# A change to a kernel

A Trainium2 kernel in raw Bass. Each change is traced through the code before it is run; then its result is given, and at the end why.

## The inputs

From the reference program:

~~~python
D_MODEL = 1024
BATCH = 1
SEQ = 256
DEPTH = 2
HEAD_DIM = 64
ATTN_SCALE = HEAD_DIM ** -0.5
ROPE_THETA = 10000.0
Q_BLOCK = 128
NEG_INF = -1e30
NORM_EPS = 1e-6
A_HEADS = D_MODEL // (4 * HEAD_DIM)
A_KV_HEADS = max(1, A_HEADS // 2)
A_WINDOW = 128
B_HEADS = D_MODEL // (4 * HEAD_DIM)
B_KV_HEADS = 1
CMP_STRIDE = 16
CMP_LEN = 2 * CMP_STRIDE
CMP_HIDDEN = 4 * HEAD_DIM
SLC_LEN = 64
SLC_TOPK = 16
NSA_WINDOW = 512
SLC_FORCED_SCORE = 1e9
C_HEAD_DIM = 128
C_HEADS = D_MODEL // (2 * C_HEAD_DIM)
CONV_WIDTH = 4
GDN_CHUNK = 64
D_FF_RAW = -(-8 * D_MODEL // 3)
D_FF = -(-D_FF_RAW // 256) * 256
A_Q = A_HEADS * HEAD_DIM
A_KV = A_KV_HEADS * HEAD_DIM
B_Q = B_HEADS * HEAD_DIM
B_KV = B_KV_HEADS * HEAD_DIM
B_GATES = 3 * B_HEADS
C_QK = C_HEADS * C_HEAD_DIM
MIX_WIDTH = A_Q + B_Q + C_QK
IN_SPLITS = (A_Q, A_KV, A_KV, B_Q, B_KV, B_KV, B_KV, B_KV, B_KV, B_KV, B_GATES, 3 * C_QK, C_QK, C_HEADS, C_HEADS)
IN_WIDTH = sum(IN_SPLITS)
N_HEADS = 16
A_HEADS_2 = 8
def setup_inputs(seed=0):
    out = dict(first_inputs(seed))
    for name, value in second_inputs(seed + 1).items():
        if name != "x":
            out[name + "_2"] = value
    return out
def setup_inputs(seed=0):
    import zlib
    import numpy as np
    out = dict(_drawn_inputs(seed))
    spreads = {}
    factors = {'attn_sinks': 5.828,
     'cmp_pe_k': 8.0,
     'cmp_pe_v': 3.861,
     'idx_k_norm_2': 3.211,
     'ffn_norm_2': 2.752,
     'conv_b_2': 2.769,
     'final_norm_2': 2.835}
    for name, (base, spread) in spreads.items():
        noise = np.random.default_rng([zlib.crc32(name.encode()), seed]).standard_normal(out[name].shape)
        drawn = base * np.exp(spread * noise) if base else spread * noise
        out[name] = jnp.asarray(drawn.astype(out[name].dtype))
    for name, factor in factors.items():
        out[name] = (out[name] * factor).astype(out[name].dtype)
    return out
~~~

## The kernel

This version passes the check below. Parts that the changes do not touch are left out, as marked.

~~~python
import concourse.bass as bass
from concourse import mybir
from contextlib import ExitStack
F32 = mybir.dt.float32
F32R = mybir.dt.float32r
ALU = mybir.AluOpType
ACT = mybir.ActivationFunctionType
AX = mybir.AxisListType
P = 128
S = 256
QT = S // P
D = 1024
KT = D // P
# ... lines 14 to 18 left out
CH = 512
HALF = KT * CH // 2
# ... lines 21 to 23 left out
ADA_FIRST = 2 * D // CH
SLOTS = 3
# ... lines 26 to 49 left out
CNW = 2782
# ... lines 51 to 53 left out
        self.eng, self.sem, self.n = eng, sem, 0
# ... lines 55 to 62 left out
def hybrid_then_mixture(nc, xT, c, vec1, vec2, consts, dist, table, ada, w_mix, w_tok, w_cmp, w_out, w_gu, w_dn,
# ... lines 64 to 66 left out
    halves = []
    count = dict(chunk=0, event=0, tile=0)
# ... lines 69 to 122 left out
    def halves_before(m):
        return 6 * (m // ADA_L) + m % ADA_L - ADA_FIRST
# ... lines 125 to 136 left out
    with ctx:
        def sb(name, shape):
            return ctx.enter_context(nc.sbuf_tensor(name, shape, F32))
        def sem(name):
            return ctx.enter_context(nc.semaphore(name))
        first_byte = (nc.sbuf_base + 31) // 32 * 32
        ring = sb("ring", [P, SLOTS, KT * CH])
# ... lines 144 to 147 left out
        sizes = dict(ring=4 * SLOTS * KT * CH, h=4 * KT * S, mix=4 * KT * S, lg=4 * DEPTH * NG * S)
# ... lines 149 to 151 left out
        cn = sb("cn", [P, CNW])
# ... lines 153 to 177 left out
        w_lo = split_part("w_lo", "ring", 0, SLOTS, KT * CH)
# ... lines 179 to 181 left out
        w_hi = split_part("w_hi", "arena", 6656, AHEAD, HALF)
# ... lines 183 to 214 left out
        cmp_part = view(5632, CH)
# ... lines 216 to 232 left out
        acc = view(18432, 2, CH)
        ada_late = view(19008, KT, CH)
# ... lines 235 to 244 left out
        bank = ctx.enter_context(nc.psum_tensor("bank", [P, 8, 512], F32))
# ... lines 246 to 255 left out
        def const(name):
            at, n = CN[name]
            return cn[:, at:at + n]
        ident = const("ident")
        upper = const("upper")
        def over(ap, n):
            return ap.rearrange("p (a m) -> p a m", a=1).to_broadcast([ap.shape[0], n, ap.shape[1]])
        def along(ap, n):
            return ap.rearrange("p (m a) -> p m a", a=1).to_broadcast([ap.shape[0], ap.shape[1], n])
# ... lines 265 to 270 stand in the diff
        slot_in = [sem(f"slot_in{s}") for s in range(SLOTS)]
        gemm_ready = sem("gemm_ready")
        gemm_freed = sem("gemm_freed")
        c_ready = sem("c_ready")
        late_sq = sem("late_sq")
        late_added = sem("late_added")
# ... lines 277 to 295 left out
        w_hi_ready = sem("w_hi_ready")
        w_lo_ready = sem("w_lo_ready")
# ... lines 298 to 368 left out
        def stage(name, us, logits_at=None):
            stages[name] = (len(units), len(units) + len(us))
            for i, U in enumerate(us):
# ... lines 372 to 375 left out
        LO, HI = slice(0, HD), slice(HD, P)
        def hybrid_units(l):
            us = []
            for qt in range(QT):
                qs, w = slice(qt * P, qt * P + P), P * (qt + 1)
                rows = [(0, LO), (1, LO), (0, HI), (1, HI)]
                us.append(dict(
                    q=[rot[r, t, qs] for t, r in rows], k=[rot[r, 2, 0:w] for _, r in rows], w=w,
                    bias=over(const("causal0") if qt == 0 else const("band1"), NG), sink=vec(l, "sink"),
# ... lines 385 to 390 left out
            for qt in range(QT):
                qs, w = slice(qt * P, qt * P + P), P * (qt + 1)
                causal = over(const("causal0") if qt == 0 else const("causal1"), NG)
                cm = const("cmp_mask")[:, qt * N_CMP:(qt + 1) * N_CMP]
                cval = const("cmp_valid")[:, qt * N_CMP:(qt + 1) * N_CMP]
# ... lines 396 to 411 left out
        def biased_units(q0, k0, v0, groups, bset, g0, sel, step=2):
            us = []
            for g in range(groups):
                for qt in range(QT):
                    qs, w = slice(qt * P, qt * P + P), P * (qt + 1)
# ... lines 417 to 444 left out
        def _(sp):
            sp.dma_start(c_in[:, :], c).then_inc(c_loaded, 16)
            def load(n, src, size):
# ... lines 448 to 450 left out
                sp.dma_start(ring[:, n % SLOTS, 0:size], src).then_inc(slot_in[n % SLOTS], 16)
            def load_phase(name, src, per_chunk, size):
# ... lines 453 to 455 left out
                for j in range(min(SLOTS, chunks)):
                    load(n0 + j, src[j], size)
                if turns > 1:
                    with sp.Fori(0, turns) as i:
                        for j in range(SLOTS):
                            sp.wait_ge(gemm_ready, i * (SLOTS * per_chunk) + e0 + per_chunk * (j + 1))
                            sp.dma_start(ring[:, (n0 + j) % SLOTS, 0:size].rearrange("p (a n) -> p a n", a=1),
                                         src[bass.ds(i * SLOTS + SLOTS + j, 1)].rearrange("a p n -> p a n"))\
                                .then_inc(slot_in[(n0 + j) % SLOTS], 16)
                    done = SLOTS * (turns + 1)
                else:
                    done = min(SLOTS, chunks)
                for j in range(done, chunks):
                    load(n0 + j, src[j], size)
            full = KT * CH
            def load_ada(m):
                load(ada_at[m], ada[m], full)
            for l in range(L1):
                if l == 0:
                    for dst, src in ((dist_sb[:, :, :], dist), (table_sb[:, :], table)):
                        sp.dma_start(dst, src).then_inc(tables_in, 16)
                    load_ada(0)
                    load_ada(1)
                    for dst, src in ((x[:, :, :], xT), (cn[:, 0:CN_FIRST], consts[:, 0:CN_FIRST]),
                                     (v1[:, :, 0:V1_FIRST], vec1[:, :, 0:V1_FIRST])):
                        sp.dma_start(dst, src).then_inc(first_in, 16)
                    for m in range(2, ADA_FIRST):
                        load_ada(m)
                m = ADA_L * l + ADA_FIRST
                for j, at in enumerate(phases[f"conv{l}"]["at"]):
                    if l == j == 0:
                        kind, value = chunk_end[at - SLOTS]
                        sp.wait_ge(acc_ready, value)
                        sp.dma_start(ring[:, at % SLOTS, 0:HALF], w_mix[0][0][:, 0:HALF]).then_inc(half_in_first, 16)
                        sp.dma_start(ring[:, at % SLOTS, HALF:2 * HALF], w_mix[0][0][:, HALF:2 * HALF])\
# ... lines 491 to 493 left out
                    if l == 0 and j == 1:
                        for dst, src in ((cn[:, CN_FIRST:CNW], consts[:, CN_FIRST:CNW]),
                                         (v1[:, :, V1_FIRST:V1W], vec1[:, :, V1_FIRST:V1W])):
                            sp.dma_start(dst, src).then_inc(consts_in, 16)
                load(phases[f"tok{l}"]["n0"], w_tok[l], KT * TOKW)
                for j, at in enumerate(phases[f"in{l}"]["at"]):
# ... lines 500 to 531 left out
        def _(pe):
# ... lines 533 to 542 left out
            def split_half(u, cols):
                n, part, size, _ = halves[u]
                hi = w_hi[:, u % AHEAD, 0:size].rearrange("p (k n) -> p k n", n=cols)
                lo = w_lo[:, n % SLOTS, part * size:(part + 1) * size].rearrange("p (k n) -> p k n", n=cols)
                return hi, lo
            def half_in(u):
                pe.wait_ge(w_lo_ready, u + 1)
# ... lines 550 to 554 left out
            def channel_tile(out, w, col, src, k0=0, ks=KT):
                (wh, wl), (xh, xl) = w, src
# ... lines 557 to 559 left out
                return last
            def normalised(first):
                def wait(k):
                    pe.wait_ge(h_ready, first + k + 1)
                return wait
# ... lines 565 to 570 stand in the diff
                        last = three(bank[:, m, 0:S], (wh[:, k, cs], wl[:, k, cs]), (xh[:, k, :], xl[:, k, :]),
                                     k == 0, k == KT - 1)
                        if k == KT - 1:
                            last.then_inc(gemm_ready, 1)
            def token_tile(out, w, lo, hi, src, qt, k0=0, ks=KT):
                (wh, wl), (xh, xl) = w, src
                qs = slice(qt * P, qt * P + P)
                for k in range(ks):
                    last = three(out, (xh[:, k0 + k, qs], xl[:, k0 + k, qs]), (wh[:, k, lo:hi], wl[:, k, lo:hi]),
                                 k0 + k == 0, k0 + k == KT - 1)
                return last
# ... lines 582 to 588 stand in the diff
                        first_tiles(w, src, ready)
                        continue
                    for m in range(2):
                        t = j + 2 * part + m
                        tile_free(name, t)
                        channel_tile(bank[:, (first_bank + t) % 4, 0:S], w, m * P, src).then_inc(gemm_ready, 1)
            def tokens_chunk(name, nn, j, first_bank=0, parts=(0, 1)):
                for part in parts:
                    u = phases[name]["u0"] + 2 * nn + part
                    half_in(u)
                    w = split_half(u, CH // 2)
                    for qt in range(QT):
                        if part == 0:
                            tile_free(name, j + qt)
                        last = token_tile(bank[:, (first_bank + j + qt) % 4, CH // 2 * part:CH // 2 * (part + 1)], w, 0, CH // 2,
# ... lines 604 to 606 left out
            def norm_sums(n):
                for k in range(KT):
# ... lines 609 to 612 left out
                            pe.wait_ge(sq_added, added.index(n) + 1)
                        else:
                            pe.wait_ge(sq_ready, sq_before[n] + k - 2)
                    elif k % 2 == 0:
                        pe.wait_ge(sq_ready, sq_before[n] + k // 2 + 1)
# ... lines 618 to 626 stand in the diff
                for k in range(KT):
                    rows = slice(32 * (k % 4), 32 * (k % 4) + 32)
                    last = nc.tensor.matmul(bank[rows, ada_bank(m), :], c_wide[:, k, :], w[:, k, :],
                                            start=k < 4, stop=k >= 4, tile_position=(0, 32 * (k % 4)))
                last.then_inc(rows_ready, 2)
            def half_dots(m, half):
# ... lines 633 to 637 left out
                w = ring[:, ada_at[m] % SLOTS, :].rearrange("p (k n) -> p k n", k=KT)
                for k in range(KT):
                    rows = slice(32 * (k % 4), 32 * (k % 4) + 32)
# ... lines 641 to 643 left out
            def modulations(m0, m1):
                for m in range(m0, m1):
                    pe.wait_ge(acc_ready, m + 1)
                    for t in range(4):
                        at = MOD_COL + 4 * m + t
                        if ada_at[m] is not None:
                            sums_m, ones = acc[:, m % 2, :], const("pick")[:, 0:1]
                        else:
                            sums_m, ones = late_sums[:, m % 2, :], const("ones")[:, 0:1]
                        last = nc.tensor.matmul(bank[:, 7, at:at + 1], sums_m[:, t * P:t * P + P], ones,
                                                start=True, stop=True)
                    last.then_inc(mod_ready, 1)
# ... lines 656 to 666 left out
                    last = nc.tensor.matmul(bank[:, U["bank"] + s // 2, (s % 2) * S:(s % 2) * S + U["w"]],
                                            U["q"][s], U["k"][s], start=True, stop=True)
# ... lines 669 to 694 left out
            def group(l, j, srcs):
# ... lines 696 to 699 left out
                for i, src in enumerate(srcs):
                    last = nc.tensor.transpose(bank[:, GROUP_BANKS[j], i * P:i * P + P], src, ident)
# ... lines 702 to 706 left out
            def rotate(l, t):
# ... lines 708 to 712 left out
                nc.tensor.matmul(bank[:, 4 + t % 2, 0:S], const("rot"), raw[:, t, :], start=True, stop=True)\
# ... lines 714 to 722 left out
            def input_columns(l, ready):
                conv_name, name, src = f"conv{l}", f"in{l}", (hi_T, h_lo)
                columns_chunk(conv_name, 0, 0, src, ready)
                columns_chunk(conv_name, 1, 4, src)
                columns_chunk(conv_name, 2, 8, src, parts=(0,))
# ... lines 728 to 730 left out
                columns_chunk(conv_name, 2, 8, src, parts=(1,))
                for qt in range(QT):
                    tile_free(f"tok{l}", qt)
                for part in range(2):
                    u = phases[f"tok{l}"]["u0"] + part
                    half_in(u)
                    for qt in range(QT):
                        last = token_tile(bank[:, qt, 0:TOKW], split_half(u, TOKW), 0, TOKW, src, qt,
# ... lines 739 to 742 left out
                columns_chunk(name, 0, 0, src, first_bank=2, parts=(0,))
                token_major(l, 2)
                columns_chunk(name, 0, 0, src, first_bank=2, parts=(1,))
                rotate(l, 0)
                rotate(l, 1)
                columns_chunk(name, 1, 4, src, first_bank=2, parts=(0,))
                rotate(l, 2)
                rotate(l, 3)
                columns_chunk(name, 1, 4, src, first_bank=2, parts=(1,))
# ... lines 752 to 756 left out
            def mixing(l):
                m = ADA_L * l + ADA_FIRST
                u0 = stages[f"hybrid{l}"][0]
                pe.wait_ge(xpe_ready, 2 * (l + 1))
                for kv in range(2):
                    nn = phases[f"cmp{l}"]["n0"] + kv
                    chunk_in(nn)
                    w = ring[:, nn % SLOTS, :].rearrange("p (k n) -> p k n", k=CMP_PAIRS)
                    for k in range(CMP_PAIRS):
                        rows = slice(32 * (k % 4), 32 * (k % 4) + 32)
# ... lines 767 to 776 left out
                for j, srcs in enumerate(lists):
                    group(l, 6 + j, srcs)
                pe.wait_ge(cmp_rows, l + 1)
                for j in range(4):
                    last = nc.tensor.matmul(bank[:, 7, 16 * j:16 * j + N_CMP], cmp_part[:, j * P:j * P + P],
                                            const("pick")[:, 0:N_CMP], start=True, stop=True)
# ... lines 783 to 799 left out
                for lv in range(LEVELS):
# ... lines 801 to 810 left out
                    if lv:
                        modulations(m + lv - 1, m + lv)
# ... lines 813 to 869 left out
            def out_half(l, half, k0, k1):
                ph = phases[f"out{l}"]
                half_in(ph["u0"] + half)
                wh, wl = split_half(ph["u0"] + half, CH // 2)
                for m in range(2):
                    cs = slice(m * P, m * P + P)
# ... lines 876 to 882 left out
            def up(name, first, m_next=None):
                ph = phases[name]
                u0, t0 = ph["u0"], ph["t0"]
                def one(j, split, free):
                    for part in range(2):
                        pe.wait_ge(w_lo_ready, split + part)
                        w = split_half(u0 + 2 * j + part, CH // 2)
# ... lines 890 to 902 left out
                if m_next:
                    turn(0, 2)
                    modulations(m_next - 1, m_next)
# ... lines 906 to 908 left out
                for j in range(SLOTS * turns, 11):
                    if m_next and j == SLOTS * turns:
                        modulations(m_next, m_next + 1)
                    one(j, u0 + 2 * j + 1, t0 + 4 * j - 3)
            def down(name, done):
                ph = phases[name]
                def part_sum(j, part):
                    u = ph["u0"] + 2 * j + part
                    half_in(u)
# ... lines 918 to 923 left out
                def next_modulation(j):
                    if name == "dn0" and j in NEXT_ADA:
# ... lines 926 to 928 left out
                        modulations(m, m + NEXT_ADA.count(j))
                pe.wait_ge(hidden_ready, done - 5)
# ... lines 931 to 933 left out
                pe.wait_ge(hidden_ready, done)
# ... lines 935 to 945 left out
            last.then_inc(tab_ready, 1)
            pe.wait_ge(c_ready, 1)
            ada_dots(0)
            ada_dots(1)
            pe.wait_ge(first_in, 16 * 3)
# ... lines 951 to 959 stand in the diff
                    pe.wait_ge(mod_read, 4)
                    norm_sums(n)
                    stream_on(4)
                pe.wait_ge(tab_copied, 2)
                m = ADA_L * l + ADA_FIRST
# ... lines 965 to 967 left out
                stream_on(4)
# ... lines 969 to 971 left out
            def woven_halves(t0, h0):
                def taken(tiles):
                    pe.wait_ge(gemm_freed, t0 + tiles)
                def columns_half(i, j):
                    half_in(h0 + i)
                    w = split_half(h0 + i, CH // 2)
# ... lines 978 to 980 left out
                def tokens_half(i, j):
                    part = i % 2
                    half_in(h0 + i)
                    w = split_half(h0 + i, CH // 2)
                    for qt in range(QT):
                        if part == 0:
                            taken(j + qt - 2)
                        last = token_tile(bank[:, WOVEN[(j + qt) % 3], CH // 2 * part:CH // 2 * (part + 1)], w, 0, CH // 2,
# ... lines 989 to 992 left out
            def out_part(l, half, k0, k1, tiles=(0, 1)):
                out = phases[f"o{l}"]
                half_in(out["u0"] + half)
                wh, wl = split_half(out["u0"] + half, CH // 2)
                for m in tiles:
# ... lines 998 to 1000 left out
                    cs = slice(m * P, m * P + P)
# ... lines 1002 to 1006 left out
            def sum_late_squares(l):
                w = (2 - l) * S
                for slot, added, squares in ((0, 5, 0), (3, 0, 7), (2, 0, 8)):
# ... lines 1010 to 1013 left out
                    last = nc.tensor.matmul(bank[:, 6, 0:w], const("ones"), late_squares[:, slot, 0:w],
                                            start=(slot == 0), stop=(slot == 2))
                last.then_inc(late_ssq, 1)
            def turn_rows(l):
                pe.wait_ge(row_ready, l + 1)
                for qt in range(QT):
                    last = nc.tensor.matmul(bank[:, 5, qt:qt + 1], rstd[0:1, qt * P:qt * P + P], const("ones")[0:1, 0:1],
# ... lines 1021 to 1033 left out
            def even_layer(first):
# ... lines 1035 to 1038 left out
                half_in(h0)
                first_tiles(split_half(h0, CH // 2), (hi_T, h_lo), normalised(first))
                sum_late_squares(0)
                columns_half(1, 2)
                for part in range(2):
                    half_in(h0 + 2 + part)
# ... lines 1045 to 1058 left out
                nc.tensor.matmul(bank[:, 6, 0:S], const("halves"), tmp[:, 0, :], start=True, stop=True)\
# ... lines 1060 to 1132 left out
            def odd_layer(first):
# ... lines 1134 to 1137 left out
                half_in(ph["u0"])
                first_tiles(split_half(ph["u0"], CH // 2), (hi_T, h_lo), normalised(first))
# ... lines 1140 to 1202 left out
            for l, woven_layer in enumerate((even_layer, odd_layer)):
                woven_layer(norm_end[n] - KT)
                norm_sums(n + 1)
                stream_on(4)
# ... lines 1207 to 1211 left out
        def _(act):
            ch = Chain(act, act_chain)
            def norm_squares(n):
                ph = phases[norm_input[n]] if norm_input[n] else None
                for j in range(4):
                    if ph:
# ... lines 1218 to 1221 left out
                        if j == 3 and n in added:
                            nc.scalar.activation(std[:, 0:1], const("eps"), ACT.Sqrt)
# ... lines 1224 to 1231 left out
                nc.scalar.activation(std[:, :], bank[:, 7, 0:S], ACT.Sqrt, bias=const("eps"), scale=1.0 / D)\
# ... lines 1233 to 1235 left out
            def norm_high(n, shift=None):
                for k in range(KT):
                    act.wait_ge(hn_ready, KT * split_norms.index(n) + k + 1)
                    if shift is None:
                        ins = nc.scalar.activation(hi_T[:, k, :], h[:, k, :], ACT.Copy)
                    else:
                        ins = nc.scalar.activation(hi_T[:, k, :], h[:, k, :], ACT.Identity, bias=shift[:, k:k + 1])
                    ins.then_inc(h_hi_ready, 1)
            def high(u, turn=None, late_now=False):
                if u >= len(halves) or (u in late and not late_now):
                    return
                n, part, size, _ = halves[u]
# ... lines 1248 to 1253 stand in the diff
                    used = halves[u - AHEAD][3]
                    act.wait_ge(gemm_ready, used if turn is None else turn * (4 * SLOTS) + used)
                nc.scalar.activation(w_hi[:, u % AHEAD, 0:size], ring[:, slot, part * size:(part + 1) * size], ACT.Copy)\
                    .then_inc(w_hi_ready, 1)
            def late_high(l, u0, u1):
                for u in range(u0, u1):
                    high(phases[f"out{l}"]["u0"] + u, late_now=True)
            def ada_rows(m):
# ... lines 1262 to 1264 left out
                nc.scalar.activation(acc[:, m % 2, :], bank[:, ada_bank(m), :], ACT.Copy).then_inc(acc_ready, 1)
            def ada_half(m, half):
# ... lines 1267 to 1269 left out
                nc.scalar.activation(acc[:, m % 2, half * S:half * S + S], bank[:, 7, 0:S], ACT.Copy)\
                    .then_inc(acc_ready if half else half_copied, 1)
            def take(name, j, dst, src, func=ACT.Copy):
                act.wait_ge(gemm_ready, phases[name]["tile_event"][j])
                nc.scalar.activation(dst, src, func).then_inc(gemm_freed, 1)
# ... lines 1275 to 1283 left out
            def copy_pt(u):
# ... lines 1285 to 1287 left out
                for kt, m in key_tiles(u):
                    last = nc.scalar.activation(pT[0:m, u % 2, kt, :], bank[0:m, 4 + kt, :], ACT.Copy)
                last.then_inc(pt_ready, 1)
            def take_conv(l, t):
                act.wait_ge(gemm_ready, phases[f"conv{l}"]["tile_event"][t])
                nc.scalar.activation(conv_in[:, t, 3:3 + S], bank[:, t % 4, 0:S], ACT.Copy)
                nc.scalar.activation(conv[:, t, :], bank[:, t % 4, 0:S], ACT.Copy,
# ... lines 1295 to 1297 left out
            def rows_of(l, part):
                for cc in range(2):
                    j, b = 2 * part + cc, 4 + cc
                    act.wait_ge(gt_ready, 15 * l + j + 1)
                    if part < 2:
# ... lines 1303 to 1306 left out
                        nc.scalar.activation(tok[:, part, GH * cc:GH * cc + GH, :], four(bank[:, b, :]), ACT.Copy)\
                            .then_inc(gt_copied, 1)
                    else:
                        for i in range(GH):
                            at = 160 + GH * cc + i
                            last = nc.scalar.activation(vb[:, GH * cc + i, :], bank[:, b, i * P:i * P + P], ACT.Copy,
                                                        scale=small[:, at:at + 1])
                        last.then_inc(gt_copied, 1)
            def input_columns(l):
# ... lines 1316 to 1351 left out
                nc.scalar.activation(small[:, 128:144], small[:, 128:144], ACT.Sqrt, bias=const("eps")).then_inc(g_fun, 1)
# ... lines 1353 to 1360 left out
            def mixing(l):
                m = ADA_L * l + ADA_FIRST
                u0 = stages[f"hybrid{l}"][0]
                def group(j, dst):
                    act.wait_ge(gt_ready, 15 * l + j + 1)
                    nc.scalar.activation(dst, four(bank[:, (j - 6) % 4, :]), ACT.Copy).then_inc(gt_copied, 1)
                act.wait_ge(gemm_ready, phases[f"cmp{l}"]["e0"] + 2)
                nc.scalar.activation(cmp_part, bank[:, 6, :], ACT.Copy).then_inc(cmp_rows, 1)
# ... lines 1369 to 1381 left out
                nc.scalar.activation(kcT[:, :], bank[:, 6, 0:N_CMP], ACT.Copy)
                nc.scalar.activation(vc[:, :], bank[0:N_CMP, 6, 64:64 + HD], ACT.Copy).then_inc(kc_ready, 1)
                for lv in range(LEVELS):
                    for half in range(2 if lv else 0):
                        act.wait_ge(t1_ready, l * 2 * LEVELS + 2 * lv + half + 1)
                        nc.scalar.activation(T1[:, 4 * half:4 * half + 4, :],
                                             four(bank[:, (2 if lv % 2 else 0) + half, :]), ACT.Copy).then_inc(t1_copied, 1)
# ... lines 1389 to 1397 left out
                for half in range(2):
                    nc.scalar.activation(U[:, 4 * half:4 * half + 4, :], four(bank[:, half, :]), ACT.Copy)
                nc.scalar.activation(wT, four(bank[:, 2, :]), ACT.Copy).then_inc(u_copied, 1)
                copy_pt(u0 + 7)
                act.wait_ge(state_ready, l + 1)
                nc.scalar.activation(st, four(bank[:, 3, :]), ACT.Copy).then_inc(state_copied, 1)
                late_high(l, 2, AHEAD)
                for cc in range(2):
# ... lines 1406 to 1412 left out
                    nc.scalar.activation(small[:, at], small[:, 144 + GH * cc:148 + GH * cc], ACT.Sqrt,
                                         bias=const("eps"), scale=1.0 / GD).then_inc(o_std, 1)
                    if cc == 0:
                        act.wait_ge(o_evac, evacs_before(stages[f"hybrid{l}"][1]))
                        nc.scalar.activation(hi_T[:, 0:4, :], mix[:, 0:4, :], ACT.Copy).then_inc(mix_hi_ready, 1)
# ... lines 1418 to 1425 left out
            def hidden_high(j):
                at = slice(2 * j, 2 * j + 2) if isinstance(j, int) else bass.ds(j * 2, 2)
                nc.scalar.activation(act_hi[:, at, :], act_T[:, at, :], ACT.Copy).then_inc(act_hi_ready, 1)
# ... lines 1429 to 1432 left out
            for a in range(2):
                nc.scalar.activation(tab_rows[:, a, :], bank[0:16, a, 0:BIAS_W], ACT.Copy).then_inc(tab_copied, 1)
# ... lines 1435 to 1477 left out
            def squares_and_high(l, n):
                u0 = phases[late_norms[l]]["u0"]
                for k in range(KT):
# ... lines 1481 to 1484 left out
                    nc.scalar.activation(hi_T[:, k, :], h[:, k, :], ACT.Copy).then_inc(h_hi_ready, 1)
# ... lines 1486 to 1501 left out
            def mix_high_woven(tiles, units_done):
                act.wait_ge(o_evac, evacs_before(units_done))
                nc.scalar.activation(mix_hi_woven[:, tiles, :], mix[:, tiles, :], ACT.Copy).then_inc(mix_hi_ready, 1)
# ... lines 1505 to 1508 left out
            def tokens_taken(name, j, at, first, half):
                for qt in range(QT):
                    act.wait_ge(gemm_ready, phases[name]["tile_event"][j + qt])
                    nc.scalar.activation(vv2[:, qt, CH * half:CH * half + CH], bank[:, WOVEN[(first + j + qt) % 3], :],
                                         ACT.Copy, scale=r_column[:, qt:qt + 1]).then_inc(gemm_freed, 1)
                high(at + AHEAD)
            def index_relu(i):
# ... lines 1516 to 1519 left out
                pair = slice(2 + 2 * (i % 2), 4 + 2 * (i % 2))
# ... lines 1521 to 1523 left out
            def even_layer():
# ... lines 1525 to 1539 left out
                nc.scalar.activation(std[:, :], bank[:, 6, 0:S], ACT.Sqrt, bias=const("eps"), scale=1.0 / HD)\
# ... lines 1541 to 1571 left out
                mix_high_woven(slice(0, 4), u0 + 4)
# ... lines 1573 to 1577 left out
                mix_high_woven(slice(4, 6), u0 + 6)
# ... lines 1579 to 1582 left out
                mix_high_woven(slice(6, KT), u0 + 8)
            def odd_layer():
# ... lines 1585 to 1611 left out
                mix_high_woven(slice(0, 4), u0 + 4)
# ... lines 1613 to 1617 left out
                mix_high_woven(slice(4, 6), u0 + 6)
                copy_pt(u0 + 7)
                mix_high_woven(slice(6, KT), u0 + 8)
            n += 1
            act.wait_ge(vec2_in, 16)
            for l, woven_layer in enumerate((even_layer, odd_layer)):
# ... lines 1624 to 1630 left out
                def value_chunk(j, turn=None):
# ... lines 1632 to 1637 left out
                    for b in range(2):
                        act.wait_ge(gemm_ready, step + ph["e0"] + 4 * j + 2 * b + 2)
                        act.wait_ge(act_ready, products)
                        for half in range(2):
                            at = 4 * j + 2 * b + half if turn is None else turn * (4 * SLOTS) + 4 * j + 2 * b + half
                            at = slice(at, at + 1) if turn is None else bass.ds(at, 1)
# ... lines 1644 to 1659 left out
        def _(dve):
# ... lines 1661 to 1668 left out
            def normalise_into(n, scale, out, sig):
                rms(n)
                for k in range(KT):
                    normalise_tile(k, scale, out, sig)
            def normalise(n, scale, shift=None):
                if n:
# ... lines 1675 to 1681 stand in the diff
                    else:
                        ins = V.scalar_tensor_tensor(out=h_lo[:, k, :], in0=h[:, k, :], scalar=shift[:, k:k + 1],
                                                     in1=hi_T[:, k, :].bitcast(F32), op0=ALU.add, op1=ALU.subtract)
                    ins.then_inc(h_ready, 1)
                    if k + NORM_AHEAD < KT:
                        normalise_tile(k + NORM_AHEAD, scale, h, hn_ready)
                if norm_input[n]:
                    low(phases[norm_input[n]]["u1"] - 1 + AHEAD)
            def low(u, turn=None, late_now=False):
                if u >= len(halves) or (u in late and not late_now):
                    return
                n, part, size, _ = halves[u]
                at = slice(part * size, (part + 1) * size)
# ... lines 1695 to 1700 stand in the diff
                    .then_inc(mix_ready, 1)
            def mix_low_woven(done, tiles):
                dve.wait_ge(mix_hi_ready, done)
                V.tensor_tensor(mix_lo[:, tiles, :], mix[:, tiles, :], mix_hi_woven[:, tiles, :].bitcast(F32), ALU.subtract)\
                    .then_inc(mix_ready, 1)
            def hidden_low(j, done):
                dve.wait_ge(act_hi_ready, done)
                at = slice(2 * j, 2 * j + 2) if isinstance(j, int) else bass.ds(j * 2, 2)
                V.tensor_tensor(act_lo[:, at, :], act_T[:, at, :], act_hi[:, at, :].bitcast(F32), ALU.subtract)\
# ... lines 1710 to 1777 left out
            def decays(l):
                dve.wait_ge(gc_ready, l + 1)
                ch(V.tensor_copy(gc, bank[:, 7, 0:NCH]))
                for i in range(NCH):
                    ch.mark(V.tensor_scalar(Dm[:, i, :], bank[:, 4 + i // 4, (i % 4) * P:(i % 4) * P + P],
                                            gc[:, i:i + 1], 0.0, ALU.subtract, ALU.min))
                for cc in range(2):
                    last = V.tensor_tensor(
                        ekd[:, 4 * cc:4 * cc + 4],
                        bank[:, 4 + cc, :].rearrange("p (a n) -> p a n", a=4)[:, :, P - 1], gc[:, 4 * cc:4 * cc + 4],
                        ALU.subtract)
# ... lines 1789 to 1798 left out
            def rope(l, t):
                dve.wait_ge(gemm_freed, phases[f"in{l}"]["t0"] + t + 1)
                dve.wait_ge(rot_ready, 6 * l + t + 1)
                ch.mark(V.tensor_tensor(tmp[:, 0, :], raw[:, t, :], const("cos"), ALU.mult))
                ch(V.tensor_tensor(tmp[:, 1, :], bank[:, 4 + t % 2, 0:S], const("sin"), ALU.mult))
                V.tensor_tensor(rot[:, t, :], tmp[:, 0, :], tmp[:, 1, :], ALU.add).then_inc(rope_done, 1)
                dve.wait_ge(rope_done, 7 * l + t + 1)
            def blocks(l):
                ch(V.memset(xpe[:, :, :, :], 0.0))
                dve.wait_ge(gemm_freed, phases[f"in{l}"]["t0"] + 8)
                for kv, pe_name in enumerate(("pe_k", "pe_v")):
                    for two, rows in enumerate((LO, HI)):
# ... lines 1811 to 1830 left out
            def input_columns(l):
                u0 = phases[f"conv{l}"]["u0"]
                def lows(i0, i1):
                    for i in range(i0, i1):
                        low(u0 + i)
# ... lines 1836 to 1864 left out
            def mixing(l):
# ... lines 1866 to 1875 left out
                V.tensor_tensor(MbT[:, 0], MT, over(const("levels")[:, 0:P], NCH), ALU.mult).then_inc(mb_ready, 1)
                recip(u0)
                logits(u0 + 1)
                for lv in range(LEVELS):
                    there = 0 if lv % 2 else 2
                    for half in range(2):
                        hs = slice(4 * half, 4 * half + 4)
                        if lv == 0:
# ... lines 1884 to 1886 left out
                            V.tensor_tensor(X[:, hs], over(ident, 4), ps, ALU.subtract)
                            V.tensor_tensor(XT[:, hs], over(ident, 4), MbT[:, 0, hs], ALU.subtract).then_inc(x_upd, 1)
                        else:
# ... lines 1890 to 1892 left out
                            if lv < LEVELS - 1:
                                ps = bank[:, there, :].rearrange("p (a n) -> p a n", a=4)
                                V.tensor_tensor(X[:, hs], X[:, hs], ps, ALU.subtract)
                            ps = bank[:, there + 1, :].rearrange("p (a n) -> p a n", a=4)
                            V.tensor_tensor(XT[:, hs], XT[:, hs], ps, ALU.subtract).then_inc(x_upd, 1)
# ... lines 1898 to 1901 left out
                    if lv >= 5:
                        low(phases[f"out{l}"]["u0"] + lv - 5, late_now=True)
# ... lines 1904 to 1906 left out
                V.tensor_tensor(U[:, GH:NCH], U[:, GH:NCH], bank[:, 0, :].rearrange("p (a n) -> p a n", a=4), ALU.subtract)\
                    .then_inc(vnew_ready, 1)
                dve.wait_ge(z_scaled, l + 1)
                for cc in range(2):
                    dve.wait_ge(o_std, 2 * l + cc + 1)
                    at = slice(152 + GH * cc, 156 + GH * cc)
# ... lines 1913 to 1919 left out
                    if cc == 0:
                        mix_low(3 * l + 1, slice(0, 4), slice(0, S))
                for cc in range(2):
                    cs = slice(cc * P, cc * P + P)
                    dve.wait_ge(mix_hi_ready, 3 * l + cc + 2)
                    V.tensor_tensor(mix_lo[:, 4:8, cs], bank[:, (3, 1)[cc], :].rearrange("p (a n) -> p a n", a=4),
                                    hi_T[:, 4:8, cs].bitcast(F32), ALU.subtract).then_inc(mix_ready, 1)
                low(phases[f"out{l}"]["u0"] + 2, late_now=True)
            def postponed(k, gain):
                V.tensor_scalar(h[:, k, :], x[:, k, :], gain[:, k:k + 1], None, ALU.mult).then_inc(hn_ready, 1)
            def postponed_low(n, k):
                dve.wait_ge(h_hi_ready, KT * split_norms.index(n) + k + 1)
                V.tensor_tensor(h_lo[:, k, :], h[:, k, :], hi_T[:, k, :].bitcast(F32), ALU.subtract).then_inc(h_ready, 1)
# ... lines 1933 to 1953 left out
            def late_norm(l):
# ... lines 1955 to 1963 left out
                low(phases["first"]["u0"] + AHEAD)
                for k in range(KT):
                    ch.mark(V.scalar_tensor_tensor(out=x[:, k, :], in0=x[:, k, :], scalar=const("final1")[:, k:k + 1],
# ... lines 1967 to 1971 left out
            def residual(name, gate, late=None):
                ph = phases[name]
                each = 2 if ph["kinds"][0] == "down" else 1
                if each == 2:
                    low(ph["u0"] + AHEAD)
                for k in range(KT):
                    if name == "dn0" and k == KT - 1:
                        dve.wait_ge(mod_ready, ADA_L + ADA_FIRST)
                        modulation(1, 0, ADA_FIRST)
# ... lines 1981 to 1999 left out
                    for u in used:
                        if u < ph["u1"] - 1 and not (each == 2 and u == ph["u0"]):
                            low(u + AHEAD)
# ... lines 2003 to 2011 left out
            def highest(qt, r0, r1):
                w = P * (qt + 1)
                mask = const("causal0") if qt == 0 else const("causal1")
# ... lines 2015 to 2036 left out
            dve.wait_ge(c_ready, 1)
            rms(0)
            n = 0
            for l in range(L1):
                if l:
# ... lines 2042 to 2048 stand in the diff
                    dve.wait_ge(mod_read, 1)
                normalise(n, gain[:, l, 0, :], mod[:, l, 0:8])
                m = ADA_L * l + ADA_FIRST
                input_columns(l)
                mixing(l)
                dve.wait_ge(mod_ready, m + 6)
                modulation(l, ADA_FIRST, ADA_L - 2)
                ch(norm_gain(l, 1))
                dve.wait_ge(w_lo_ready, phases[f"out{l}"]["u0"] + AHEAD)
# ... lines 2058 to 2060 left out
                def gate_chunk(j, turn=None):
                    step = 0 if turn is None else turn * (4 * SLOTS)
                    tiles = 0 if turn is None else turn * (2 * SLOTS)
                    for b in range(2):
# ... lines 2065 to 2067 left out
                        at = slice(at, at + 1) if turn is None else bass.ds(at, 1)
# ... lines 2069 to 2071 left out
                        low(ph["u0"] + 2 * j + b + AHEAD, turn)
# ... lines 2073 to 2082 left out
                if l == L1 - 1:
                    dve.wait_ge(vec2_in, 16)
                    ch(V.tensor_tensor(both_gains, const("final1"), vec_b(0, "norm_attn"), ALU.mult))
                residual(f"dn{l}", mod[:, l, 40:48], (0, n + 3, both_gains) if l == L1 - 1 else None)
                n += 2
            def index_sums(i):
                g, qt, w = i // QT, i % QT, P * (i % QT + 1)
                dve.wait_ge(ix_relu, i + 1)
                for s in range(NG):
                    col = wi[:, qt, NG * g + s:NG * g + s + 1]
                    src = rel[:, i % 2, s, 0:w]
                    if g == 0 and s == 0:
                        ins = V.tensor_scalar(score[:, qt, 0:w], src, col, None, ALU.mult)
                    else:
                        ins = V.scalar_tensor_tensor(out=score[:, qt, 0:w], in0=src, scalar=col,
# ... lines 2098 to 2103 left out
            def even_layer():
# ... lines 2105 to 2107 left out
                for i in range(1, 4):
                    low(h0 + i + AHEAD)
                dve.wait_ge(gemm_freed, phases["even"]["t0"])
                V.tensor_tensor(qk2[:, 24, :], qk2[:, 24, :], rstd[:, :], ALU.mult).then_inc(k_scaled, 1)
                low(h0 + 4 + AHEAD)
# ... lines 2113 to 2115 left out
                V.scalar_tensor_tensor(out=qk2[:, 24, :], in0=qk2[:, 24, :], scalar=const("knorm"), in1=r_first,
                                       op0=ALU.mult, op1=ALU.mult).then_inc(ki_ready, 1)
                low(h0 + 5 + AHEAD)
                low(h0 + 6 + AHEAD)
                index_sums(0)
                index_sums(1)
                low(h0 + 7 + AHEAD)
                index_sums(2)
                index_sums(3)
                low(h0 + 8 + AHEAD)
# ... lines 2126 to 2128 left out
                low(h0 + 9 + AHEAD)
# ... lines 2130 to 2134 left out
                low(h0 + 10 + AHEAD)
                recip(u0)
                highest(0, 4, 8)
                low(h0 + 11 + AHEAD)
# ... lines 2139 to 2142 left out
                low(h0 + 12 + AHEAD)
# ... lines 2144 to 2147 left out
                low(h0 + 13 + AHEAD)
# ... lines 2149 to 2153 left out
                low(h0 + 14 + AHEAD)
# ... lines 2155 to 2158 left out
                low(h0 + 15 + AHEAD)
# ... lines 2160 to 2162 left out
                mix_low_woven(mixed + 1, slice(0, 4))
                low(h0 + 16 + AHEAD)
                evac(u0 + 4)
                scale_keys(14, "even", 24)
                low(h0 + 17 + AHEAD)
# ... lines 2168 to 2170 left out
                mix_low_woven(mixed + 2, slice(4, 6))
# ... lines 2172 to 2175 left out
                mix_low_woven(mixed + 3, slice(6, KT))
            def odd_layer():
# ... lines 2178 to 2180 left out
                low(h0 + AHEAD)
                late_norm(1)
                scale_keys(2, "odd", 4)
                low(h0 + 1 + AHEAD)
                low(h0 + 2 + AHEAD)
                late_columns(1)
                logits(u0)
                low(h0 + 3 + AHEAD)
                logits(u0 + 1)
                recip(u0)
                low(h0 + 4 + AHEAD)
                recip(u0 + 1)
                low(h0 + 5 + AHEAD)
                evac(u0)
                scale_keys(6, "odd", 10)
                low(h0 + 6 + AHEAD)
                logits(u0 + 2)
                evac(u0 + 1)
                low(h0 + 7 + AHEAD)
# ... lines 2200 to 2202 left out
                low(h0 + 8 + AHEAD)
# ... lines 2204 to 2455 left out
~~~

## The check

Each version is built for the chip and then run in the instruction-level simulator with its race detector on. The run must end, and the outputs must be finite and agree with the reference within bounds. A version can fail by a data race, a semaphore race, a deadlock, NaN or inf, wrong values, a read of memory that it has not written, or a refusal by the build. The simulator fills memory that was never written with NaN and refuses most reads of bytes that still belong to an earlier tile.

## Change 1, to the kernel above

~~~diff
--- before.py
+++ after.py
@@ -265,6 +265,8 @@
         first_in = sem("first_in")
         consts_in = sem("consts_in")
         half_in_first = sem("half_in_first")
+        first_hi_ready = sem("first_hi_ready")
+        first_lo_ready = sem("first_lo_ready")
         tables_in = sem("tables_in")
         vec2_in = sem("vec2_in")
         c_loaded = sem("c_loaded")
@@ -565,6 +567,8 @@
             def first_tiles(w, src, ready):
                 (wh, wl), (xh, xl) = w, src
                 for k in range(KT):
+                    if k == KT // 2:
+                        half_in(0)
                     ready(k)
                     for m in range(2):
                         cs = slice(m * P, m * P + P)
@@ -582,7 +586,10 @@
             def columns_chunk(name, nn, j, src, ready=None, first_bank=0, parts=(0, 1)):
                 for part in parts:
                     u = phases[name]["u0"] + 2 * nn + part
-                    half_in(u)
+                    if u == 0:
+                        pe.wait_ge(first_lo_ready, 1)
+                    else:
+                        half_in(u)
                     w = split_half(u, CH // 2)
                     if ready and j + part == 0:
                         tile_free(name, 0)
@@ -618,9 +625,9 @@
                     last = nc.tensor.matmul(bank[:, 7, 0:S], const("ones"), h[:, k, :],
                                             start=(k == 0), stop=(k == KT - 1))
                 last.then_inc(ssq_ready, 1)
-            def stream_on(count):
+            def stream_on(count, src=cn[:, 0:CH]):
                 for _ in range(count):
-                    nc.tensor.matmul(bank[:, 6, :], const("ones"), cn[:, 0:CH], start=True, stop=True)
+                    nc.tensor.matmul(bank[:, 6, :], const("ones"), src, start=True, stop=True)
             def ada_dots(m):
                 chunk_in(ada_at[m])
                 w = ring[:, ada_at[m] % SLOTS, :].rearrange("p (k n) -> p k n", k=KT)
@@ -951,9 +958,11 @@
             norm_sums(0)
             ada_dots(2)
             pe.wait_ge(std_ready, 1)
-            modulations(0, ADA_FIRST - 1)
+            modulations(0, ADA_FIRST - 2)
+            stream_on(3, x[:, 0:2, :])
             ada_dots(ADA_FIRST - 1)
-            modulations(ADA_FIRST - 1, ADA_FIRST)
+            modulations(ADA_FIRST - 2, ADA_FIRST)
+            stream_on(4, x[:, 0:2, :])
             n = 0
             for l in range(L1):
                 if l:
@@ -1248,6 +1257,10 @@
                 slot, arrived = n % SLOTS, 16 * (n // SLOTS + 1)
                 if u == 0:
                     act.wait_ge(half_in_first, 16)
+                    for part, done in enumerate((first_hi_ready, w_hi_ready)):
+                        at = slice(part * HALF // 2, (part + 1) * HALF // 2)
+                        nc.scalar.activation(w_hi[:, 0, at], ring[:, slot, at], ACT.Copy).then_inc(done, 1)
+                    return
                 elif part == 0 or u == 1:
                     act.wait_ge(slot_in[slot], arrived if turn is None else turn * 16 + arrived)
                 if u >= AHEAD:
@@ -1675,7 +1688,11 @@
                     rms(n)
                 for k in range(NORM_AHEAD):
                     normalise_tile(k, scale, h, hn_ready)
+                if n == 0:
+                    first_low(0)
                 for k in range(KT):
+                    if n == 0 and k == 2:
+                        first_low(1)
                     dve.wait_ge(h_hi_ready, KT * split_norms.index(n) + k + 1)
                     if shift is None:
                         ins = V.tensor_tensor(h_lo[:, k, :], h[:, k, :], hi_T[:, k, :].bitcast(F32), ALU.subtract)
@@ -1695,6 +1712,11 @@
                 dve.wait_ge(w_hi_ready, u + 1 if turn is None else turn * (2 * SLOTS) + u + 1)
                 V.tensor_tensor(w_lo[:, n % SLOTS, at], ring[:, n % SLOTS, at], w_hi[:, u % AHEAD, 0:size].bitcast(F32),
                                 ALU.subtract).then_inc(w_lo_ready, 1)
+            def first_low(part):
+                at = slice(part * HALF // 2, (part + 1) * HALF // 2)
+                dve.wait_ge((first_hi_ready, w_hi_ready)[part], 1)
+                V.tensor_tensor(w_lo[:, 0, at], ring[:, 0, at], w_hi[:, 0, at].bitcast(F32), ALU.subtract)\
+                    .then_inc((first_lo_ready, w_lo_ready)[part], 1)
             def mix_low(done, tiles, cs):
                 dve.wait_ge(mix_hi_ready, done)
                 V.tensor_tensor(mix_lo[:, tiles, cs], mix[:, tiles, cs], hi_T[:, tiles, cs].bitcast(F32), ALU.subtract)\
@@ -2042,7 +2064,6 @@
                     ch(V.memset(conv_in[:, :, 0:3], 0.0))
                 if l == 0:
                     dve.wait_ge(first_in, 16 * 3)
-                    low(0)
                     dve.wait_ge(mod_ready, ADA_FIRST)
                     modulation(0, 0, ADA_FIRST)
                     norm_gain(0, 0).then_inc(mod_read, 1)
~~~

### Trace

1. The hunks in order.
 - Semaphores `first_hi_ready` and `first_lo_ready` are added.
 - `first_tiles`: at `k == KT // 2` PE runs `half_in(0)`, which waits on `w_lo_ready`.
 - `columns_chunk`: for `u == 0` PE waits `first_lo_ready >= 1` instead of `half_in(0)`.
 - `stream_on` takes a `src`; bank 6 is its output.
 - PE prologue: modulations split as 0..1, then 2..3; two `stream_on` calls over `x[:, 0:2, :]`.
 - ACT `high(0)`: two copies `ring[:, slot, at]` to `w_hi[:, 0, at]`, incrementing `first_hi_ready` and `w_hi_ready`.
 - DVE `normalise(0)`: calls `first_low(0)` before the loop and `first_low(1)` at `k == 2`.
 - DVE `first_low`: reads `ring[:, 0, at]` and `w_hi[:, 0, at]`, writes `w_lo[:, 0, at]`.
 - DVE prologue: `low(0)` is removed.

2. Semaphore counts. `first_hi_ready`, `first_lo_ready` each go 0 to 1 once, by one instruction. `w_hi_ready` still gains one for u = 0, from the second copy, and `w_lo_ready` one, from `first_low(1)`. Later waits `w_hi_ready >= u + 1` and `w_lo_ready >= u + 1` keep their counts. No second incrementer appears.

3. Split of the half. HALF = 8·512/2 = 2048 elements, 256 columns per k. Part 0 is 0..1023, that is k = 0..3; part 1 is 1024..2047, k = 4..7. PE reads k = 0..3 behind `first_lo_ready` and stops at k = 4 for `half_in(0)`. The split matches. For later `first_tiles` callers `half_in(0)` asks for `w_lo_ready >= 1`, long met.

4. Could PE and DVE wait on each other? PE at k = 4 needs `first_low(1)`. DVE issues it at its own k = 2, after h tiles 0 and 1, and it needs only ACT's second copy. That copy needs `half_in_first >= 16`. No PE tile of this phase stands before it in the printed lines. No cycle shows.

5. The prologue on PE. `modulations(0, 2)` waits `acc_ready >= 2`; `ada_dots(3)` follows; `modulations(2, 4)` then waits 3 and 4. ACT's `acc[:, m % 2, :]` for m = 3 reuses the half of m = 1, whose modulation precedes. ACT's `ada_rows` guards and `ada_bank` are left out, so bank reuse between m = 2 and 3 or with bank 6 cannot be settled here. The source `x[:, 0:2, :]` is 512 fp32 per partition, one bank, and PE has passed `first_in >= 48`, so x has landed.

6. Which ring slot holds half 0? `high` derives it: `slot, arrived = n % SLOTS, 16 * (n // SLOTS + 1)`, and the removed `low(0)` used `n % SLOTS` too. `first_low` writes a literal 0. ADA_FIRST = 2·1024/512 = 4. SP loads ada chunks 0, 1, 2, 3 through `load(ada_at[m], ada[m], full)` before the conv0 chunk. `slot_in` is counted as 16 for each turn of a slot, so numbers must follow the load order: ada = 0..3, conv0 = 4, 5, 6. With SLOTS = 3, ada 0..3 take slots 0, 1, 2, 0, and conv0 chunk 0 is n = 4, slot 1. SP agrees in form: it waits on `chunk_end[at - SLOTS]`, chunk 1, through `acc_ready`, and writes `ring[:, at % SLOTS, 0:HALF]`, which is slot 1. Four loads cannot leave the next number at 3, and the numbering line itself, being left out, shows no gap that would make it 6.

7. What lies in slot 0 when `first_low` runs? `w_lo = split_part("w_lo", "ring", 0, SLOTS, KT * CH)` names the ring's own bytes, so `low` subtracts in place. `first_low(0)` therefore reads ring slot 0 and overwrites elements 0..1023 of it in place. Slot 0 held ada chunk 3. Is PE's read of it finished? DVE passes `mod_ready >= ADA_FIRST`, which follows `acc_ready` 4 and so `ada_dots(3)`. That pair is ordered.

8. The next occupant of slot 0 is conv0 chunk 2, n = 6. 3·C_QK = 1536 columns at 512 a chunk gives three chunks, 4, 5, 6. Its DMA needs only the end of chunk 3, by the same rule the printed first load uses: `acc_ready` at 4. After that SP is free to write `ring[:, 0, :]`. DVE gets to `first_low` after `mod_ready` 4, which also comes after `acc_ready` 4, and then waits only `first_hi_ready` and `w_hi_ready`, raised by copies of slot 1.
 - No DVE increment gates the load of chunk 6, and DVE takes no wait on `slot_in[0]` here.
 - The DMA write and DVE's read and write of slot 0 are unordered. The Trainium skill says DMA data is known to have landed only at the full semaphore count, and none is awaited.

9. Consequences beyond that. PE's `split_half(0, 256)` takes lo from `w_lo[:, n % SLOTS]` = slot 1. Nothing subtracted there for u = 0, so PE uses the full weights as the low part, next to hi in slot 1: roughly doubled products in the first two tiles. The values would also be wrong, and chunk 6's first half damaged if its DMA landed first.

10. Weighing. The semaphore counts and the k split hold. The literal slot 0 against slot 1 is certain to misplace the subtraction. It yields wrong values at the output, but the race detector meets the unordered DMA and DVE accesses to ring slot 0 earlier in the run. The remaining doubt is the unseen numbering of chunks. The forecast is a data race.

Verdict before the run: it fails with a data race (chance of passing: 12 in 100).

### Result

The version read memory that it had not written, or went out of bounds.

~~~text
RuntimeError: Attempt to read data for sbuf tensor w_lo_49 (id: 33) accessed memory that's potentially conflicting with
  - ring (line 139, 
~~~

## Trying a fix

Step 9, resting on step 6, found this: PE's `split_half(0, 256)` reads `w_lo` slot 1, which `first_low` never wrote, so those bytes are still `ring`'s, as the cut message says. The repair must supply chunk 4's slot in `first_low`; ACT, PE and SP already derive theirs.

~~~diff
--- before.py
+++ after.py
@@ -1716,5 +1716,6 @@
                 at = slice(part * HALF // 2, (part + 1) * HALF // 2)
                 dve.wait_ge((first_hi_ready, w_hi_ready)[part], 1)
-                V.tensor_tensor(w_lo[:, 0, at], ring[:, 0, at], w_hi[:, 0, at].bitcast(F32), ALU.subtract)\
+                slot = halves[0][0] % SLOTS
+                V.tensor_tensor(w_lo[:, slot, at], ring[:, slot, at], w_hi[:, 0, at].bitcast(F32), ALU.subtract)\
                     .then_inc((first_lo_ready, w_lo_ready)[part], 1)
             def mix_low(done, tiles, cs):
~~~

The subtraction now runs in the slot that ACT copied and PE reads, behind `first_hi_ready` for k = 0..3 and `w_hi_ready` for k = 4..7. It no longer touches slot 0, so the clash with chunk 6's load goes too. No count or space changes. The remaining risk lies in what the first fault hid: everything that runs behind the refused read, later users of bank 6 included. That risk looks small. Chance of passing: 86 in 100.

The patched version passed the check.

The run confirms that the subtraction belongs in the slot that `halves[0][0] % SLOTS` names; the patched version was not run on a chip. That this is chunk 4 in slot 1 rests on the left-out numbering, so the try inferred it. The patch cures the fault: it adds no wait and keeps the split half, the reordered modulations and the `stream_on` calls. No run tested those alone. The printed lines show no other place to mend.

## Why change 1 failed

The deciding rule comes from the stated check: bytes that two tensors share belong to the name that last wrote them, and most reads under the other name are refused, as PE's was here. `split_part("w_lo", "ring", 0, ...)` makes such a pair. Before the change, `low(0)` wrote `w_lo[:, n % SLOTS, at]`, the same index that `split_half` reads.

A chip would be harmed (not run): by the code, PE would take the full weights as their low part, which would roughly double the first tiles' products if `three`, whose definition is left out, adds the low-part product, and `first_low` would subtract from bytes of another chunk.

The trace in hindsight. Step 10 went wrong. Step 6 found the slot and step 9 found the very read, but step 10 filed it as "wrong values at the output". The question left out was under which name those bytes were last written. Step 7 had quoted the `split_part` line for `w_lo`, and the check refuses most reads of bytes that still belong to an earlier tile, so step 9 already held the likely refusal. Step 9's words "next to hi in slot 1" are also false: `split_half` takes hi from `w_hi[:, u % AHEAD, ...]`, and `split_part("w_hi", "arena", ...)` lays that over the arena, not over the ring.

Step 10 then assumed that the race of step 8 is met "earlier in the run". That was not shown: whether the DMA of chunk 6 is ordered against `first_low` rests on a guard in `load` that step 8 inferred from the printed wait for the first conv half. The run reported no such race. In the patched version `first_low` does not touch slot 0, so it lacks that possible second fault.

To carry over. When a special-case helper replaces a general one over an aliased ring, compare its literal slot with the consumer's index expression. If they give different slots, ask under which name the consumer's bytes were last written before ranking the failure as wrong values.
